# A change to a kernel

A Trainium2 kernel in Tile. Each change is traced through the code before it is run; then its result is given, and at the end why.

## The inputs

From the reference program:

~~~python
D_MODEL = 1024
BATCH = 1
SEQ = 512
DEPTH = 2
RMS_EPS = 1e-6
LN_EPS = 1e-5
MIX_WIDTH = D_MODEL
POOL_WIDTH = MIX_WIDTH // 2
POOL_WINDOWS = (2, 4, 8, 16)
POOL_GROUPS = len(POOL_WINDOWS)
POOL_GROUP_DIM = POOL_WIDTH // POOL_GROUPS
SSM_WIDTH = MIX_WIDTH - POOL_WIDTH
SSM_GROUP_DIM = 16
SSM_GROUPS = SSM_WIDTH // SSM_GROUP_DIM
SSM_STATE = 64
DT_MIN = 0.001
DT_MAX = 0.1
CONV_CHANNELS = D_MODEL
CONV_KERNEL = 31
N_EVEN = (DEPTH + 1) // 2
N_ODD = DEPTH // 2
HEAD_DIM = 64
D_FF = 2816
ROPE_THETA = 10000.0
NORM_EPS = 1e-6
NEG_INF = -1e30
A_HEADS = 4
A_VDIM = 2 * HEAD_DIM
A_OUT = A_HEADS * A_VDIM
A_QBLOCK = 128
A_SIZES = (2 * A_HEADS * HEAD_DIM, 2 * A_HEADS * HEAD_DIM, A_OUT)
A_COLS = sum(A_SIZES)
B_HEADS = 8
B_DIM = B_HEADS * HEAD_DIM
B_W_RANK = 64
B_A_RANK = 64
B_G_RANK = 128
B_GN_EPS = 64e-5
B_SIZES = (B_DIM, B_DIM, B_DIM, B_W_RANK, B_A_RANK, B_G_RANK)
B_COLS = sum(B_SIZES)
AB_COLS = A_COLS + B_COLS
C_HEADS = 8
C_KV_GROUPS = 2
CMP_BLOCK = 32
def setup_inputs(seed=0):
    out = dict(first_inputs(seed))
    for name, value in second_inputs(seed + 1).items():
        if name != "x":
            out[name + "_2"] = value
    return out
def setup_inputs(seed=0):
    import zlib
    import numpy as np
    out = dict(_drawn_inputs(seed))
    spreads = {}
    factors = {'ssm_a_re': 64.0,
     'conv_ln_b': 4.896,
     'ffa_norm_2': 4.165,
     'ffb_norm_2': 5.979,
     'diff_subln_2': 21.805,
     'rwkv_a0_2': 3.754,
     'rwkv_kk_2': 5.02,
     'rwkv_ka_2': 2.889,
     'rwkv_lnw_2': 33.538,
     'rwkv_lnb_2': 34.207,
     'nsa_pe_k_2': 64.0,
     'nsa_pe_v_2': 34.576,
     'mlstm_conv_b_2': 64.0,
     'mlstm_ig_b_2': 64.0,
     'mlstm_norm_2': 64.0,
     'final_norm_2': 7.474,
     'ssm_b_re': 2.973,
     'ssm_b_im': 2.998,
     'ssm_c_re': 2.967,
     'ssm_c_im': 2.964,
     'cd_w_in_2': 4.65,
     'cd_w_out_2': 3.624,
     'nsa_w1_k_2': 8.0,
     'nsa_w2_k_2': 8.0,
     'nsa_w1_v_2': 5.131,
     'nsa_w2_v_2': 3.847,
     'mlstm_conv_w_2': 8.0,
     'mlstm_fg_b_2': 8.0}
    for name, (base, spread) in spreads.items():
        noise = np.random.default_rng([zlib.crc32(name.encode()), seed]).standard_normal(out[name].shape)
        drawn = base * np.exp(spread * noise) if base else spread * noise
        out[name] = jnp.asarray(drawn.astype(out[name].dtype))
    for name, factor in factors.items():
        out[name] = (out[name] * factor).astype(out[name].dtype)
    return out
~~~

## The kernel

This version passes the check below. Parts that the changes do not touch are left out, as marked.

~~~python
import math
from contextlib import ExitStack
import numpy as np
import concourse.bass as bass
import concourse.tile as tile
from concourse import mybir
from concourse.masks import make_identity
F32 = mybir.dt.float32
F16 = mybir.dt.float16
AF = mybir.ActivationFunctionType
ALU = mybir.AluOpType
PSUM = bass.MemoryType.PSUM
DRAM = bass.MemoryType.DRAM
P = 128
T = 512
D = 1024
KD = D // P
FF = 2816
KF = FF // P
WS = 64.0
IWS = 1.0 / WS
FS = 16.0
NEG = -1e30
# ... lines 24 to 29 stand in the diff
def _chunks(w, cols, c=P):
    k = w.shape[0] // P
    w = w[:, cols].reshape(k, P, -1, c)
    return np.ascontiguousarray(w.transpose(2, 1, 0, 3)).reshape(-1, P, k * c)
def _pv(v):
    return np.ascontiguousarray(v.reshape(-1, P).T)
def _cols(*spans):
    return np.concatenate([np.arange(a, b) for a, b in spans])
def _layout(inp):
# ... lines 39 to 79 left out
    A = 1536
# ... lines 81 to 116 left out
def _consts():
# ... lines 118 to 136 left out
    o["c_cnt"] = np.broadcast_to(np.stack([1.0 / np.minimum(pos, w) for w in WINDOWS])[None], (P, 4, 16))
    blk = (p[:, None] // 64) == (p[None, :] // 64)
    o["c_bo"] = blk.astype(np.float32)
    o["c_bo2"] = (p[:, None] // 64 == np.arange(2)[None, :]).astype(np.float32)
    r, t64 = p[:, None] % 64, np.arange(64)[None, :]
# ... lines 142 to 148 stand in the diff
        self.tc, self.nc, self.A, self.out = tc, tc.nc, A, out
        self.taps = taps or {}
        nc = self.nc
        pool = lambda *a, **k: ctx.enter_context(tc.tile_pool(*a, **k))
        self.cp = pool(name="cp", bufs=1)
        self.wst = pool(name="wst", bufs=3)
        self.wsp = pool(name="wsp", bufs=3)
        self.hp = pool(name="hp", bufs=2)
        self.nk = pool(name="nk", bufs=2)
        self.rb = self.inv = self.fn = None
        self.stream = ""
        self.dr = pool(name="dr", bufs=1, space=DRAM)
        cp = self.cp
# ... lines 162 to 165 left out
        self.ident = cp.tile([P, P], F32, name="ident")
# ... lines 167 to 173 left out
    def const(self, pool, name, shape):
        t = pool.tile(shape, F32, name=name)
        self.nc.scalar.dma_start(t, self.A[name])
        return t
# ... lines 178 to 183 left out
    def aux(self):
        n = "a" + self.stream
        return self.pp.tile([P, T], F32, name=n, bufs=self.banks[n])
# ... lines 187 to 189 left out
    def small(self, shape, name, bufs=2):
        return self.nk.tile(shape, F32, name=name + self.stream, bufs=bufs)
# ... lines 192 to 194 left out
    def wload(self, src):
# ... lines 196 to 199 left out
        wh = self.wsp.tile([P, 1024], F16, name="wh")
        nc.scalar.activation(wh[:, :n], st[:, :n], AF.Copy, scale=WS)
# ... lines 202 to 207 stand in the diff
    def form1(self, src, kn, xh, xl):
        wh, wl = self.wload(src)
        ps = self.mm()
        for k in range(kn):
            s = slice(k * P, (k + 1) * P)
            self.nc.tensor.matmul(ps, wh[:, s], xh[:, k], start=(k == 0), stop=False)
            self.nc.tensor.matmul(ps, wh[:, s], xl[:, k], start=False, stop=False)
            self.nc.tensor.matmul(ps, wl[:, s], xh[:, k], start=False, stop=(k == kn - 1))
        return ps
    def form2(self, src, kn, xh, xl, dst, c=P):
        wh, wl = self.wload(src)
        wh = wh[:, :kn * c].rearrange("p (k c) -> p k c", k=kn)
        wl = wl[:, :kn * c].rearrange("p (k c) -> p k c", k=kn)
        ps = self.mm()[:, :4 * c].rearrange("p (t c) -> p t c", t=4)
        for t in range(4):
            s = slice(t * P, (t + 1) * P)
            for k in range(kn):
                self.nc.tensor.matmul(ps[:, t], xh[:, k, s], wh[:, k], start=(k == 0), stop=False)
                self.nc.tensor.matmul(ps[:, t], xh[:, k, s], wl[:, k], start=False, stop=False)
                self.nc.tensor.matmul(ps[:, t], xl[:, k, s], wh[:, k], start=False, stop=(k == kn - 1))
        self.nc.vector.tensor_tensor(dst, ps, self.rhoc.unsqueeze(2).to_broadcast([P, 4, c]), op=ALU.mult)
# ... lines 229 to 231 left out
        ps = self.aux()
# ... lines 233 to 239 left out
    def rstd(self, s, n, eps):
        nc = self.nc
        ps = self.aux()
# ... lines 243 to 245 left out
        nc.vector.tensor_scalar(r, ps[:, :4], 1.0 / n, eps, op0=ALU.mult, op1=ALU.add)
        return self.rows(self.pow(r, -0.5), range(4))
    def moments(self):
        nc = self.nc
# ... lines 250 to 256 stand in the diff
        ps = self.aux()
        for j in range(4):
            t = slice(j * P, (j + 1) * P)
            nc.tensor.matmul(ps[:, j:j + 1], s[:, t], self.ones, start=True, stop=False)
            nc.tensor.matmul(ps[:, j:j + 1], q[:, t], self.ones, start=False, stop=True)
        v = self.cp.tile([P, 4], F32, name="nv", bufs=4)
        nc.vector.tensor_scalar(v, ps[:, :4], 1.0 / D, 1e-6, op0=ALU.mult, op1=ALU.add)
# ... lines 264 to 270 stand in the diff
        nc = self.nc
        V = nc.vector
        g = self.norms[:, i]
        if self.fn is not None:
# ... lines 275 to 284 stand in the diff
                V.scalar_tensor_tensor(h, self.x[:, m], g[:, m:m + 1], self.rb, op0=ALU.mult, op1=ALU.mult)
            self.split(hh[:, m], hl[:, m], h, V if m >= 6 else None)
        v = self.moments()
        r = self.pow(v, -0.5)
        t = self.cp.tile([P, 4], F32, name="rhoc", bufs=2)
# ... lines 290 to 293 left out
        if self.fn is not None:
            R = self.rows(r, range(4))
# ... lines 296 to 303 left out
        self.rb = self.spread(r, "rb")
        inv = self.cp.tile([P, 4], F32, name="inv", bufs=2)
        nc.gpsimd.tensor_tensor(inv, v, self.plus[:, :4], op=ALU.pow)
        self.inv = inv
        return hh, hl
    def norm_out(self, i, dst):
# ... lines 310 to 321 stand in the diff
        with ExitStack() as c:
            self.psum(c, mm=6, a=2)
            fp = c.enter_context(self.tc.tile_pool(name="fp", bufs=1))
            fw = c.enter_context(self.tc.tile_pool(name="fw", bufs=2))
            hh, hl = self.norm(ni)
            fh = fp.tile([P, KF, T], F16, name="fh")
# ... lines 328 to 361 left out
        V = self.nc.vector
# ... lines 363 to 366 left out
        V.tensor_scalar(k, k, 12582912.0, None, op0=ALU.subtract)
# ... lines 368 to 373 left out
        V.tensor_scalar(k, k, 127.0, 8388608.0, op0=ALU.add, op1=ALU.mult)
        V.tensor_copy(ki, k)
        V.scalar_tensor_tensor(out, p, 1.0, ki.bitcast(F32), op0=ALU.add, op1=ALU.mult)
    def s5_params(self, sp, tp):
        nc, A = self.nc, self.A
        V, G = nc.vector, nc.gpsimd
        S = {}
# ... lines 381 to 386 left out
        sm = lambda n, *s: sp.tile([P] + list(s or (16,)), F32, name=n)
# ... lines 388 to 399 left out
        V.tensor_scalar(k, k, 12582912.0, None, op0=ALU.subtract)
# ... lines 401 to 410 left out
        cs = S["cs"] = sm("cs", 7, 16)
# ... lines 412 to 433 left out
        kr, ki, k1, k2 = sm("kr"), sm("ki"), sm("k1"), sm("k2")
# ... lines 435 to 452 left out
    def s5_tables(self, S, q, qp, tp):
        nc = self.nc
        V, G = nc.vector, nc.gpsimd
        R = {}
        gs = slice(4 * q, 4 * q + 4)
        pr, pi, bb = S["pr"], S["pi"], S["bb"]
        R["a8"] = qp.tile([P, 4, 64], F32, name="a8")
# ... lines 460 to 476 left out
        V.tensor_tensor(CR, pw(pr), cb(0), op=ALU.mult)
        G.tensor_tensor(w[0], pw(pi), cb(1), op=ALU.mult)
        V.tensor_sub(CR, CR, w[0])
        V.tensor_tensor(CI, pw(pi), cb(0), op=ALU.mult)
        G.tensor_tensor(w[1], pw(pr), cb(1), op=ALU.mult)
        f = lambda t: t.rearrange("p g j h -> p (g j h)")
        V.scalar_tensor_tensor(f(CI), f(CI), -1.0, f(w[1]), op0=ALU.mult, op1=ALU.subtract)
        ps = self.aux()[:, :P]
# ... lines 485 to 489 left out
        kt = tp.tile([P, P], F32, name="kt")
# ... lines 491 to 493 left out
        Tm = R["T"] = qp.tile([P, 8, P], F32, name="Tm")
# ... lines 495 to 515 left out
    def s5_scan(self, R, q, ud, yd, qp, ek):
        nc = self.nc
        V, G = nc.vector, nc.gpsimd
# ... lines 519 to 526 left out
        ps = self.aux().rearrange("p (r a b) -> p r a b", r=2, a=4)
        for part in range(2):
            for g in range(4):
                for h in range(2):
                    hs = slice(h * 64, (h + 1) * 64)
# ... lines 532 to 536 left out
        V.tensor_tensor(u[0], xr, ct, op=ALU.mult)
        V.tensor_tensor(u[1], xi, st, op=ALU.mult)
        V.tensor_tensor(u[2], xi, ct, op=ALU.mult)
        V.tensor_tensor(u[3], xr, st, op=ALU.mult)
# ... lines 541 to 556 left out
            nc.tensor.matmul(ps[:, g // 2], R["T"][:, g], Ug[:, g], start=True, stop=False)
# ... lines 558 to 567 left out
    def even(self):
        nc, A = self.nc, self.A
        V, G = nc.vector, nc.gpsimd
        with ExitStack() as c:
            open_ = lambda n, b=1: c.enter_context(self.tc.tile_pool(name=n, bufs=b))
# ... lines 573 to 579 left out
            vec = self.const(sp, "ev_vec", [P, 2, 4])
            hh, hl = self.norm(0)
            S = self.s5_params(sp, tp)
# ... lines 583 to 585 left out
            cs = lambda t: t.rearrange("p (c s) -> p c s", s=8)
            for m in range(4):
                ps = self.form1(A["ev_in"][m], KD, hh, hl)
                V.tensor_mul(uS[:, m].rearrange("p s c -> p c s"), cs(ps), cs(self.rho))
                nc.sync.dma_start(ud[m].rearrange("g h s c -> (g h) s c"), uS[:, m])
            ys = []
            self.stream = "q"
            for q in range(4):
# ... lines 594 to 601 stand in the diff
                G.memset(u[:, 0:16], 0.0)
                self.scaled(u[:, 16:], ps)
# ... lines 604 to 619 left out
                V.scalar_tensor_tensor(z, pp, vec[:, 0, g:g + 1], z, op0=ALU.mult, op1=ALU.mult)
                self.split(yh[:, g], yl[:, g], z)
            zs = []
            for i in range(4):
                ps = self.form1(A["ev_in"][12 + i], KD, hh, hl)
                z = sp.tile([P, T], F32, name=f"zs{i}")
# ... lines 626 to 633 stand in the diff
                self.split(vh[:, m], vl[:, m], v, V)
            tc8 = lambda t: t.rearrange("p (t c) -> p c t", t=8)
            for i in range(4):
                pv = self.form1(A["glu"][2 * i], 4, vh, vl)
                pg = self.form1(A["glu"][2 * i + 1], 4, vh, vl)
# ... lines 639 to 646 left out
    def odd(self):
        nc, A = self.nc, self.A
        V, G = nc.vector, nc.gpsimd
        with ExitStack() as c:
            open_ = lambda n, b=1: c.enter_context(self.tc.tile_pool(name=n, bufs=b))
# ... lines 652 to 655 left out
            vec = self.const(sp, "od_vec", [P, 3, 8])
            mo = sp.tile([P, P], F32, name="mo")
            G.memset(mo, 1.0 / D)
            hh, hl = self.norm(1)
            V.tensor_scalar(taps, taps, 0.5, None, op0=ALU.mult)
            cs, zs = [None] * 8, [None] * 8
            gs = [sp.tile([P, 32 + T], F32, name=f"g{i}") for i in range(8)]
# ... lines 663 to 673 left out
            def conv(i, nv):
                cv = cs[i] = sp.tile([P, T], F32, name=f"cv{i}")
                bias = vec[:, 0, i:i + 1]
# ... lines 677 to 705 left out
            nc.scalar.activation(m0, mean, AF.Copy, scale=2.0)
            for i in range(8):
                late(i)
            dm = self.aux()
            s = self.nk.tile([P, T], F32, name="nsum", bufs=1)
# ... lines 711 to 728 stand in the diff
                nc.scalar.activation(t, cs[m], AF.Silu, bias=vec[:, 2, m:m + 1])
                V.tensor_mul(t, t, zs[m])
                self.split(yh[:, m], yl[:, m], t)
            self.stream = ""
            self.project_out("od_out", yh, yl)
    def rope(self, tk, dst, src, cs, tag="swap"):
        nc = self.nc
        sw = tk.tile([P, T], F32, name="swap", tag=tag)
        for j in range(4):
            nc.sync.dma_start(sw[j * 32:(j + 1) * 32], src[(j ^ 1) * 32:(j ^ 1) * 32 + 32])
        nc.gpsimd.tensor_mul(dst, src, cs[:, 0])
        nc.gpsimd.tensor_mul(sw, sw, cs[:, 1])
# ... lines 741 to 753 stand in the diff
        cols = slice(i * P, (i + 1) * P)
        hs = (slice(0, 64), slice(64, 128))
        tt = lambda name: tk.tile([P, T], F32, name=name)
# ... lines 757 to 766 stand in the diff
        V.tensor_scalar(ld, ld, cd, cd, op0=ALU.mult, op1=ALU.add)
        lc = tt("tb")
# ... lines 769 to 771 left out
        nc.scalar.activation(px, ld, AF.Exp)
        pi = tt("tc")
# ... lines 774 to 819 stand in the diff
                for j in range(4):
                    ch = 4 * e + j
                    nc.tensor.matmul(ps[:, j * P:(j + 1) * P], BK[hs[hb], ch // 2, (ch % 2) * P:(ch % 2) * P + P],
                                     KR[hs[hb], :, ch * 64:ch * 64 + 64], start=True, stop=True)
# ... lines 824 to 827 left out
        Lb = wk.tile([64, 16, 16], F32, name="Lb")
        bd = self.dr.tile([8, 8, 16, 16], F32, name=f"bd{i}")
        for kb in range(8):
            q, e, n = slice(16 * kb, 16 * kb + 16), kb // 4, 16 * (kb % 4)
            src = SL[q].rearrange("p h (a e) t -> p (h a) e t", e=2)[:, :, e, n:n + 16]
            (nc.sync if kb % 2 else nc.scalar).dma_start(bd[:, kb].rearrange("u s t -> s u t"), src)
# ... lines 834 to 849 stand in the diff
            w = tmp[:, :n * m].rearrange("p (a b) -> p a b", a=n)
            V.tensor_tensor(w, Lb[:, j, m:].unsqueeze(2).to_broadcast([64, n, m]),
                            xb[:, j, :m].unsqueeze(1).to_broadcast([64, n, m]), op=ALU.mult)
            V.tensor_tensor(xb[:, m:, :m], xb[:, m:, :m], w, op=ALU.subtract)
        V.tensor_copy(Xb[:, 1], xb.rearrange("p i c -> p c i"))
        xd = self.dr.tile([2, 8, 8, 16, 16], F32, name=f"xd{i}")
        for a in range(2):
            (nc.sync if a else nc.scalar).dma_start(xd[a].rearrange("u k r c -> (u k) (r c)"), Xb[:, a])
        for kb in range(8):
# ... lines 859 to 864 stand in the diff
            ps = c8(self.aux())
            for hb, pr, e, u in units:
                nc.tensor.matmul(ps[hs[e], u], SL[hs[e], hb, 2 * pr + e], X[hs[e], 0, u], start=True, stop=True)
            V.tensor_mul(Tt, ps, K["inv"][:, lv].unsqueeze(1).to_broadcast([P, 8, 64]))
            if lv == 0:
# ... lines 870 to 873 left out
            for hb, pr, e, u in units:
                nc.tensor.matmul(p2[hs[e], u], Tt[hs[e], u], X[hs[e], 1, u], start=True, stop=True)
            if lv == 0:
                V.tensor_sub(X[:, 0], X[:, 0], ps)
            V.tensor_sub(X[:, 1], X[:, 1], p2)
        ps = c8(self.aux())
# ... lines 880 to 899 stand in the diff
            pr, e, cc = ch // 2, ch % 2, slice(ch * 64, ch * 64 + 64)
            o = hs[e]
            un = Un[o, pr].rearrange("p h b -> p (h b)")
            if S is None:
                V.tensor_scalar(UV[o, ch], un, -1.0, None, op0=ALU.mult)
# ... lines 905 to 908 left out
            if ch < 7:
# ... lines 910 to 915 left out
                for b in hs:
                    if S is None:
                        V.tensor_scalar(n[b, b], ps[b, b], pcn[b, ch:ch + 1], None, op0=ALU.mult)
                    else:
                        V.scalar_tensor_tensor(n[b, b], ps[b, b], pcn[b, ch:ch + 1], d[b, b], op0=ALU.mult, op1=ALU.add)
            for hb, b in enumerate(hs):
                nc.tensor.matmul(py[b, cc], UV[:, ch, b], SA[:, hb, ch], start=(ch == 0), stop=False)
# ... lines 923 to 943 stand in the diff
            nc.tensor.matmul(ps[:, 2 * j:2 * j + 2], s[:, j * P:(j + 1) * P], bo2, start=True, stop=True)
# ... lines 945 to 951 stand in the diff
            nc.tensor.transpose(ps[:, j * P:(j + 1) * P], rb[:, 2 * j:2 * j + 2].rearrange("p a b -> p (a b)"), self.ident)
        return ps
    def diff_head(self, h, K, dk, yh, yl, q, k, vt):
        nc = self.nc
        V, G = nc.vector, nc.gpsimd
        o = dk.tile([P, 4, P], F32, name="do")
        ss = dk.tile([P, 4], F32, name="dss")
# ... lines 959 to 966 stand in the diff
                ps = self.aux()[:, :n]
                nc.tensor.matmul(ps, q[b, qt * P:(qt + 1) * P], k[b, :n], start=True, stop=True)
                pe.append(self.soft(dk, ps, mask, n, mx[:, cp:cp + 1], ls[:, cp:cp + 1], tag=f"pe{cp}"))
            V.reciprocal(ls, ls)
            V.tensor_mul(ls[:, 1:2], ls[:, 1:2], K["lamf"])
            G.tensor_scalar(pe[1][:, :n], pe[1][:, :n], ls[:, 1:2], None, op0=ALU.mult)
            V.scalar_tensor_tensor(pe[0][:, :n], pe[0][:, :n], ls[:, 0:1], pe[1][:, :n], op0=ALU.mult, op1=ALU.subtract)
            ps = self.aux()
            for kt in range(qt + 1):
# ... lines 976 to 986 stand in the diff
        V.tensor_mul(o, o, r.unsqueeze(2).to_broadcast([P, 4, P]))
# ... lines 988 to 994 stand in the diff
        nc, A = self.nc, self.A
        V, G = nc.vector, nc.gpsimd
        with ExitStack() as c:
            open_ = lambda n, b=1: c.enter_context(self.tc.tile_pool(name=n, bufs=b))
# ... lines 999 to 1001 left out
            tk = open_("m_t")
            wk = open_("m_w")
            dk = open_("m_d")
            K = {}
            K["vec"] = self.const(sp, "rk_vec", [P, 7, 4])
            mu = self.const(sp, "ab_mu", [P, 14])
            K["bo"] = self.const(sp, "c_bo", [P, P])
# ... lines 1009 to 1015 stand in the diff
            K["causal"] = self.const(sp, "c_causal", [P, T])
            cs = self.const(sp, "c_rope", [P, 2, T])
            sub = self.const(sp, "subln", [P, 1])
            lam = sp.tile([64, 4], F32, name="lam")
            nc.scalar.dma_start(lam, A["lam"])
# ... lines 1021 to 1023 left out
            hh, hl = self.norm(4)
            for n, j in (("w0h", 0), ("a0h", 1)):
                K[n] = sp.tile([P, 4], F32, name=n)
                V.tensor_scalar(K[n], K["vec"][:, j], 0.5, None, op0=ALU.mult)
# ... lines 1028 to 1037 left out
            le = sp.tile([P, 2], F32, name="le")
            nc.scalar.activation(le, ps[:, :2], AF.Exp)
            K["lamf"] = sp.tile([P, 1], F32, name="lamf")
# ... lines 1041 to 1056 stand in the diff
                    shifted(ps, n, t)
                    if n == 0:
                        nc.scalar.activation(K["wa"][0:64], t[0:64], AF.Tanh)
                        V.tensor_copy(K["wa"][64:128], t[64:128])
                    else:
                        nc.scalar.activation(K["gs"], t, AF.Tanh, scale=0.5)
# ... lines 1063 to 1092 stand in the diff
        V = nc.vector
        g32 = K["g32"]
        pi, pf = self.aux(), self.aux()
        for t in range(4):
            nc.tensor.transpose(pi[0:4, t * P:(t + 1) * P], g32[:, t, 24:28], self.ident)
# ... lines 1098 to 1103 left out
        nc.scalar.activation(e, e, AF.Exp, scale=-1.0)
        V.tensor_scalar(e, e, 1.0, None, op0=ALU.add)
        nc.scalar.activation(e, e, AF.Ln)
        V.scalar_tensor_tensor(x, x, 0.0, e, op0=ALU.min, op1=ALU.subtract)
        one = r4("gone", "raw")
        V.memset(one, 1.0)
        V.tensor_tensor_scan(b, one, x, 0.0, op0=ALU.mult, op1=ALU.add)
# ... lines 1111 to 1114 left out
        ps = self.aux()
# ... lines 1116 to 1122 left out
    def compress(self, s, K, sp, cw, zt):
        nc, A = self.nc, self.A
        V, G = nc.vector, nc.gpsimd
        zs = cw.tile([P, 2, T], F32, name="zst")
        for g in range(2):
            gs = slice(g * 64, g * 64 + 64)
# ... lines 1129 to 1138 left out
        ps = self.acc()
# ... lines 1140 to 1151 left out
        V.tensor_scalar(u, u, 0.044715, 1.0, op0=ALU.mult, op1=ALU.add)
        V.tensor_mul(u, u, x)
        nc.scalar.activation(u, u, AF.Tanh, scale=math.sqrt(2.0 / math.pi))
        hid = t("ch")
        V.scalar_tensor_tensor(hid, u, 1.0, x, op0=ALU.add, op1=ALU.mult)
        ps = self.aux()
        if s == "k":
# ... lines 1159 to 1163 left out
            cs = self.const(cw, "c_rope_c", [P, 2, 31])
# ... lines 1165 to 1181 left out
    def nsa_pair(self, i, K, nk, yh, yl, q):
        nc = self.nc
        V, G = nc.vector, nc.gpsimd
        g = i // 2
        o = nk.tile([P, 4, P], F32, name="no")
        for qt in range(4):
            n = (qt + 1) * P
            for hb in range(2):
# ... lines 1190 to 1192 left out
                mx = nk.tile([P, 3], F32, name="nmx", bufs=2)
                ls = nk.tile([P, 3], F32, name="nls", bufs=2)
                po = self.acc()
                for j in range(3):
                    ps = self.aux()
                    if j == 0:
                        m, mask, keys = 31, K["cmpm"][:, qt], K["kcmp"][b, g * 31:g * 31 + 31]
                    else:
                        m, mask = n, K["causal"][:, 384 - qt * P:512]
# ... lines 1202 to 1205 left out
                    at = nk.tile([P, 4, P], F32, name="nat")
# ... lines 1207 to 1228 left out
        ps = self.aux()
        for qt in range(4):
            nc.tensor.transpose(ps[:, qt * P:(qt + 1) * P], o[:, qt], self.ident)
        self.split(yh[:, i], yl[:, i], ps, V)
    def mlstm_head(self, h, K, ms, yh, yl):
        nc = self.nc
        V, G = nc.vector, nc.gpsimd
        b = slice((h % 2) * 64, (h % 2) * 64 + 64)
        q, k, tg, vt = K["qk"][h // 2], K["qk"][2 + h // 2], K["tg"], K["dv"]
# ... lines 1238 to 1270 left out
        for t in range(4):
            sq = ms.tile([P, P], F32, name="msq")
# ... lines 1273 to 1275 left out
        ps = self.aux()
# ... lines 1277 to 1281 left out
    def mix1(self):
        nc, A = self.nc, self.A
        V, G = nc.vector, nc.gpsimd
        with ExitStack() as c:
            open_ = lambda n, b=1: c.enter_context(self.tc.tile_pool(name=n, bufs=b))
# ... lines 1287 to 1290 left out
            nk = open_("x_n", 2)
# ... lines 1292 to 1295 left out
            K["valid"] = self.const(sp, "c_valid", [P, 1])
            self.rot = self.const(sp, "c_rot", [P, P])
            cs = self.const(sp, "c_rope", [P, 2, T])
            cwt = self.const(sp, "ml_cw", [P, 4, 4])
            K["mv"] = self.const(sp, "ml_vec", [P, 2, 4])
# ... lines 1301 to 1308 stand in the diff
                zt = nk.tile([P, T], F32, name="sm")
                self.scaled(zt, dense(4 + j))
                K[s + "cmp"] = self.compress(s, K, sp, cw, zt)
            for j, n in enumerate(("ks", "kw")):
                s = nk.tile([P, T], F32, name="sm")
# ... lines 1314 to 1334 left out
                s = nk.tile([P, T], F32, name="sm")
# ... lines 1336 to 1339 left out
            def qk(n):
                ps = dense(n)
                raw = ms.tile([P, 4 + T], F32, name="raw")
# ... lines 1343 to 1374 left out
    def run(self, segs=SEGS):
        for s in segs:
            if s == "fn":
                self.fn = 2
            elif s == "out":
                with ExitStack() as c:
                    self.psum(c, a=2)
                    self.norm_out(9, self.out)
            elif s.startswith("ff"):
                self.ffn(s[2:], {"a0": 3, "b0": 5, "a1": 6, "b1": 8}[s[2:]])
            else:
                getattr(self, s)()
def kernel(**inputs):
# ... lines 1388 to 1401 left out
    got = np.asarray(r.results[0]["out_0"])
    return np.ascontiguousarray(got.transpose(1, 0, 2).reshape(D, T).T)[None]
~~~

## The check

Each version is built for the chip and then run in the instruction-level simulator with its race detector on. The run must end, and the outputs must be finite and agree with the reference within bounds. A version can fail by a data race, a semaphore race, a deadlock, NaN or inf, wrong values, a read of memory that it has not written, or a refusal by the build. The simulator fills memory that was never written with NaN and refuses most reads of bytes that still belong to an earlier tile. Tile gives a tile its slot at its first write; tiles of one tag take their slots in the order in which the code first writes them, while other ready work may be reordered; a deadlock over slots is found when the kernel is built.

## Change 1, to the kernel above

~~~diff
--- before.py
+++ after.py
@@ -24,6 +24,7 @@
 WINDOWS = (2, 4, 8, 16)
 LAM_INIT = 0.8 - 0.6 * math.exp(0.0)
 AB_ORDER = (0, 1, 2, 3, 4, 14, 15, 5, 6, 7, 16, 17, 8, 9, 10, 18, 19, 11, 12, 13, 20, 21)
+HIGH = 0
 CONV = (31, 0, 31, 0, 31, 0, 31, 16)
 FIRST, LAST = (0, 1, 2, 4), (3, 6, 5, 7)
 SEGS = ("even", "odd", "fn", "ffa0", "mix0", "ffb0", "ffa1", "mix1", "ffb1", "out")
@@ -142,7 +143,6 @@
     o["c_rkm"] = np.concatenate([r < t64, r <= t64], 1)
     o["c_inv"] = np.concatenate([
         (r // (2 * w) == t64 // (2 * w)) & (r // w % 2 == 1) & (t64 // w % 2 == 0) for w in (16, 32)], 1)
-    o["c_eye"] = np.broadcast_to(np.eye(16).reshape(1, 256), (64, 256))
     return {k: np.ascontiguousarray(np.asarray(v, np.float32)) for k, v in o.items()}
 class Net:
     def __init__(self, ctx, tc, A, out, taps=None):
@@ -202,6 +202,8 @@
         wl = self.wsp.tile([P, 1024], F16, name="wl")
         nc.vector.scalar_tensor_tensor(wl[:, :n], st[:, :n], WS, wh[:, :n], op0=ALU.mult, op1=ALU.subtract)
         return wh, wl
+    def parts(self, name):
+        return self.hp.tile([P, KD, T // 2], F32, name=name).bitcast(F16)
     def split(self, hi, lo, src, eng=None):
         self.nc.scalar.activation(hi, src, AF.Copy)
         (eng or self.nc.gpsimd).tensor_sub(lo, src, hi)
@@ -250,7 +252,7 @@
         s = self.nk.tile([P, T], F32, name="nsum", bufs=1)
         nc.scalar.activation(s, self.x[:, 0], AF.Square)
         for m in range(1, KD):
-            q = self.nk.tile([P, T], F32, name="nsq")
+            q = self.nk.tile([P, T], F32, name="nsq", bufs=3)
             nc.scalar.activation(q, self.x[:, m], AF.Square)
             if m < KD - 1:
                 nc.vector.tensor_add(s, s, q)
@@ -264,7 +266,7 @@
         return v
     def spread(self, r, name):
         ps = self.rows(r, range(4))
-        t = self.cp.tile([P, T], F32, name=name, bufs=2)
+        t = self.cp.tile([P, T], F32, name=name)
         self.nc.scalar.activation(t, ps, AF.Copy)
         return t
     def norm(self, i):
@@ -275,10 +277,10 @@
             gg = self.cp.tile([P, KD], F32, name="gg")
             V.tensor_mul(gg, g, self.norms[:, self.fn])
             g = gg
-        hh = self.hp.tile([P, KD, T], F16, name="hh")
-        hl = self.hp.tile([P, KD, T], F16, name="hl")
+        hh = self.parts("hh")
+        hl = self.parts("hl")
         for m in range(KD):
-            h = self.nk.tile([P, T], F32, name="nh")
+            h = self.nk.tile([P, T], F32, name="nh", tag="nsq", bufs=3)
             if self.rb is None:
                 V.tensor_scalar(h, self.x[:, m], g[:, m:m + 1], None, op0=ALU.mult)
             else:
@@ -310,12 +312,12 @@
         nc = self.nc
         R = self.rows(self.pow(self.moments(), -0.5), range(4))
         for m in range(KD):
-            o = self.nk.tile([P, T], F32, name="nh")
+            o = self.nk.tile([P, T], F32, name="nh", tag="nsq", bufs=3)
             nc.vector.scalar_tensor_tensor(o, self.x[:, m], self.norms[:, i, m:m + 1], R, op0=ALU.mult, op1=ALU.mult)
             (nc.sync if m % 2 else nc.scalar).dma_start(dst[:, m], o)
-    def project_out(self, name, yh, yl):
+    def project_out(self, name, yh, yl, k0=0, k1=KD):
         for m in range(KD):
-            ps = self.form1(self.A[name][m], KD, yh, yl)
+            ps = self.form1(self.A[name][m, :, k0 * P:k1 * P], k1 - k0, yh[:, k0:k1], yl[:, k0:k1])
             self.nc.vector.scalar_tensor_tensor(self.x[:, m], ps, IWS, self.x[:, m], op0=ALU.mult, op1=ALU.add)
     def ffn(self, tag, ni):
         nc = self.nc
@@ -594,8 +596,8 @@
                 R = self.s5_tables(S, q, qp, tp)
                 ys.append(self.s5_scan(R, q, ud, yd, qp, ek))
             self.stream = ""
-            yh = self.hp.tile([P, KD, T], F16, name="hh")
-            yl = self.hp.tile([P, KD, T], F16, name="hl")
+            yh = self.parts("hh")
+            yl = self.parts("hl")
             for g in range(4):
                 ps = self.form1(A["ev_in"][4 + g], KD, hh, hl)
                 u = ek.tile([P, 16 + T], F32, name="up", bufs=1)
@@ -626,8 +628,8 @@
                 self.scaled(z, ps)
                 nc.scalar.activation(z, z, AF.Silu)
                 zs.append(z)
-            vh = self.hp.tile([P, KD, T], F16, name="hh")
-            vl = self.hp.tile([P, KD, T], F16, name="hl")
+            vh = self.parts("hh")
+            vl = self.parts("hl")
             for m in range(4):
                 v = ys[m].rearrange("p t c -> p (t c)")
                 V.scalar_tensor_tensor(v, uS[:, m].rearrange("p t c -> p (t c)"), vec[:, 1, m:m + 1], v, op0=ALU.mult, op1=ALU.add)
@@ -711,18 +713,18 @@
             for n, m in enumerate(FIRST + LAST):
                 V.tensor_sub(cs[m], cs[m], m0)
                 nc.tensor.matmul(dm, mo, cs[m], start=(n == 0), stop=(n == 7))
-                q = s if n == 0 else self.nk.tile([P, T], F32, name="nsq")
+                q = s if n == 0 else self.nk.tile([P, T], F32, name="nsq", bufs=3)
                 nc.scalar.activation(q, cs[m], AF.Square)
                 if n:
                     V.tensor_add(s, s, q)
-            q = self.nk.tile([P, T], F32, name="nsq")
+            q = self.nk.tile([P, T], F32, name="nsq", bufs=3)
             nc.scalar.activation(q, dm, AF.Square)
             V.scalar_tensor_tensor(s, q, -8.0, s, op0=ALU.mult, op1=ALU.add)
             for m in range(8):
                 V.tensor_sub(cs[m], cs[m], dm)
             R = self.rstd(s, D, 1e-5)
-            yh = self.hp.tile([P, KD, T], F16, name="hh")
-            yl = self.hp.tile([P, KD, T], F16, name="hl")
+            yh = self.parts("hh")
+            yl = self.parts("hl")
             for m in range(8):
                 V.scalar_tensor_tensor(cs[m], cs[m], vec[:, 1, m:m + 1], R, op0=ALU.mult, op1=ALU.mult)
                 t = ok.tile([P, T], F32, name="lt")
@@ -741,13 +743,12 @@
         nc.vector.tensor_add(dst, dst, sw)
     def soft(self, tk, ps, mask, n, mx, ls, tag="sp"):
         nc = self.nc
-        sm = tk.tile([P, T], F32, name="sm")
-        nc.vector.tensor_tensor_reduce(sm[:, :n], ps, mask, 1.0, -3e38, ALU.add, ALU.max, accum_out=mx)
+        pe = tk.tile([P, T], F32, name=tag, bufs=2)
+        nc.vector.tensor_tensor_reduce(pe[:, :n], ps, mask, 1.0, -3e38, ALU.add, ALU.max, accum_out=mx)
         nc.vector.tensor_scalar(mx, mx, -0.125, None, op0=ALU.mult)
-        pe = tk.tile([P, T], F32, name=tag)
-        nc.scalar.activation(pe[:, :n], sm[:, :n], AF.Exp, bias=mx, scale=0.125, accum_out=ls)
+        nc.scalar.activation(pe[:, :n], pe[:, :n], AF.Exp, bias=mx, scale=0.125, accum_out=ls)
         return pe
-    def rwkv_pair(self, i, K, sp, tk, wk, yh, yl, r, k, v):
+    def rwkv_prepare(self, i, K, sp, tk, wk, r, k, v):
         nc = self.nc
         V, G = nc.vector, nc.gpsimd
         vec = K["vec"]
@@ -757,10 +758,10 @@
         c4 = lambda t: t.rearrange("p (a b) -> p a b", a=4)
         c8 = lambda t: t.rearrange("p (a b) -> p a b", a=8)
         pairs = lambda t: t.rearrange("p (a e b) -> p a e b", a=4, e=2)
-        lora = wk.tile([P, 2, P], F32, name="lora", bufs=2)
-        nc.scalar.dma_start(lora, self.A["lora"][:, :, cols])
-        ps = self.aux()
-        nc.tensor.matmul(ps, lora[0:64, 0], K["wa"][0:64], start=True, stop=True)
+        lora = wk.tile([P, P], F32, name="lora")
+        nc.scalar.dma_start(lora, self.A["lora"][:, 0, cols])
+        ps = self.aux()
+        nc.tensor.matmul(ps, lora[0:64], K["wa"][0:64], start=True, stop=True)
         ld = tt("ta")
         nc.scalar.activation(ld, ps, AF.Tanh, scale=0.5, bias=K["w0h"][:, i:i + 1])
         cd = -0.5 * math.exp(-0.5)
@@ -774,46 +775,32 @@
         nc.scalar.activation(pi, lc, AF.Exp, scale=-1.0)
         pt = lc
         nc.scalar.activation(pt, lc, AF.Exp)
-        pcn = sp.tile([P, 8], F32, name="pcn", bufs=2)
+        pcn = sp.tile([P, 8], F32, name="pcn", bufs=3)
         V.tensor_copy(pcn, pt[:, 63::64])
         sq = tt("td")
         nc.scalar.activation(sq, k, AF.Square, scale=vec[:, 2, i:i + 1])
-        R = self.rstd2(sq, K["bo2"], 1.0, 1e-12)
+        rb = wk.tile([P, 8, 64], F32, name="nrb", tag="Tt")
+        R = self.rstd2(sq, K["bo2"], 1.0, 1e-12, rb)
         kk = tt("td")
         V.scalar_tensor_tensor(kk, k, vec[:, 2, i:i + 1], R, op0=ALU.mult, op1=ALU.mult)
-        KR = sp.tile([P, 2, T], F32, name="KR")
+        KR = K["buf"]("KR", i).rearrange("p (a b) -> p a b", a=2)
         V.tensor_mul(KR[:, 0], kk, px)
         G.tensor_mul(KR[:, 1], r, pt)
         ps = self.aux()
-        nc.tensor.matmul(ps, lora[64:128, 0], K["wa"][64:128], start=True, stop=True)
+        nc.tensor.matmul(ps, lora[64:128], K["wa"][64:128], start=True, stop=True)
         a = tt("ta")
         nc.scalar.activation(a, ps, AF.Tanh, scale=0.5, bias=K["a0h"][:, i:i + 1])
         V.tensor_scalar(a, a, 0.5, 0.5, op0=ALU.mult, op1=ALU.add)
         V.tensor_mul(kk, kk, a)
-        BK = sp.tile([P, 4, 256], F32, name="BK")
+        BK = K["buf"]("BK", i).rearrange("p (a b) -> p a b", a=4)
         for e in range(2):
             V.tensor_mul(BK[:, :, e * 192:e * 192 + 64], pairs(kk)[:, :, e], pairs(pi)[:, :, e])
         V.tensor_scalar(a, a, vec[:, 3, i:i + 1], K["ka1"][:, i:i + 1], op0=ALU.mult, op1=ALU.add)
         G.tensor_mul(k, k, a)
         V.tensor_mul(BK[:, :, 64:192], c4(k), c4(pi))
         V.scalar_tensor_tensor(r, r, vec[:, 4, i:i + 1], k, op0=ALU.mult, op1=ALU.mult)
-        ps = self.aux()
-        nc.tensor.matmul(ps, K["bo"], r, start=True, stop=True)
-        bv = sp.tile([P, T], F32, name="bv", bufs=2)
-        V.tensor_mul(bv, ps, v)
-        UV = sp.tile([P, 8, P], F32, name="UV")
-        ps = c4(self.aux())
-        for ch in range(8):
-            nc.tensor.matmul(ps[hs[1 - ch % 2], ch // 2], c8(v)[:, ch], self.ident, start=True, stop=True)
-        for e in range(2):
-            nc.scalar.activation(UV[hs[1 - e], e::2], ps[hs[1 - e]], AF.Copy)
-        tq = sp.tile([P, 4, P], F32, name="tq")
-        ps = self.aux()
-        for j in range(4):
-            nc.tensor.transpose(ps[:, j * P:(j + 1) * P], KR[:, 0, j * P:(j + 1) * P], self.ident)
-        nc.scalar.activation(tq, c4(ps), AF.Copy)
-        SL = sp.tile([P, 2, 8, 64], F32, name="SL")
-        SA = sp.tile([P, 2, 8, 64], F32, name="SA")
+        SL = K["buf"]("SL", i).rearrange("p (h c t) -> p h c t", h=2, c=8)
+        SA = K["buf"]("SA", i).rearrange("p (h c t) -> p h c t", h=2, c=8)
         for hb in range(2):
             for e in range(2):
                 ps = self.aux()
@@ -834,16 +821,10 @@
         nc.sync.dma_start(Lb, bd.rearrange("u k s t -> (u k) s t"))
         X = sp.tile([P, 2, 8, 64], F32, name="XY")
         G.memset(X, 0.0)
-        tb = sp.tile([P, 8, P], F32, name="tbk")
-        for e in range(2):
-            ps = self.aux()
-            for j in range(4):
-                nc.tensor.transpose(ps[:, j * P:(j + 1) * P],
-                                    BK[:, 2 * e + j // 2, (j % 2) * P:(j % 2) * P + P], self.ident)
-            nc.scalar.activation(tb[:, 4 * e:4 * e + 4], c4(ps), AF.Copy)
         Xb = wk.tile([64, 2, 16, 16], F32, name="Xb")
         xb = Xb[:, 0]
-        V.tensor_copy(xb, K["eye"])
+        G.memset(xb, 0.0)
+        G.memset(xb.rearrange("p a b -> p (a b)")[:, 0::17], 1.0)
         tmp = wk.tile([64, 64], F32, name="xtmp", bufs=2)
         for j in range(15):
             n, m = 15 - j, j + 1
@@ -859,6 +840,30 @@
             q, n = slice(16 * kb, 16 * kb + 16), 16 * (kb % 4)
             (nc.sync if kb % 2 else nc.scalar).dma_start(
                 X[q, :, :, n:n + 16].rearrange("p a u c -> p (a u) c"), xd[:, :, kb].rearrange("a u r c -> r (a u) c"))
+        ps = self.aux()
+        nc.tensor.matmul(ps, K["bo"], r, start=True, stop=True)
+        bv = sp.tile([P, T], F32, name="bv", bufs=2)
+        V.tensor_mul(bv, ps, v)
+        UV = K["buf"]("UV", i).rearrange("p (c t) -> p c t", c=8)
+        ps = c4(self.aux())
+        for ch in range(8):
+            nc.tensor.matmul(ps[hs[1 - ch % 2], ch // 2], c8(v)[:, ch], self.ident, start=True, stop=True)
+        for e in range(2):
+            nc.scalar.activation(UV[hs[1 - e], e::2], ps[hs[1 - e]], AF.Copy)
+        tb = K["buf"]("tb", i).rearrange("p (c t) -> p c t", c=8)
+        for e in range(2):
+            ps = self.aux()
+            for j in range(4):
+                nc.tensor.transpose(ps[:, j * P:(j + 1) * P],
+                                    BK[:, 2 * e + j // 2, (j % 2) * P:(j % 2) * P + P], self.ident)
+            nc.scalar.activation(tb[:, 4 * e:4 * e + 4], c4(ps), AF.Copy)
+        return dict(i=i, pcn=pcn, KR=KR, bv=bv, UV=UV, tb=tb, SL=SL, SA=SA, X=X)
+    def rwkv_solve(self, R, K, sp, wk):
+        nc = self.nc
+        V = nc.vector
+        hs = (slice(0, 64), slice(64, 128))
+        c8 = lambda t: t.rearrange("p (a b) -> p a b", a=8)
+        SL, X, KR, UV = (R[n] for n in ("SL", "X", "KR", "UV"))
         units = [(hb, pr, e, 4 * hb + pr) for hb in range(2) for pr in range(4) for e in range(2)]
         for lv in range(2):
             Tt = wk.tile([P, 8, 64], F32, name="Tt")
@@ -880,20 +885,35 @@
         for hb, pr, e, u in units:
             r_ = hs[1 - e]
             nc.tensor.matmul(ps[hs[e], u], SL[r_, hb, 2 * pr + e], UV[r_, 2 * pr + e, hs[hb]], start=True, stop=True)
-        lv = sp.tile([P, 8, 64], F32, name="lv", tag="BK")
+        lv = wk.tile([P, 8, 64], F32, name="lv", tag="Tt")
         nc.scalar.activation(lv, ps, AF.Copy)
         ps = c8(self.aux())
         for hb, pr, e, u in units:
             nc.tensor.matmul(ps[hs[e], u], X[hs[e], 1, u], lv[hs[e], u], start=True, stop=True)
         Un = sp.tile([P, 4, 2, 64], F32, name="Un")
         nc.scalar.activation(Un, ps.rearrange("p (h a) b -> p a h b", h=2), AF.Copy)
+        tq = sp.tile([P, 4, P], F32, name="tq")
+        ps = self.aux()
+        for j in range(4):
+            nc.tensor.transpose(ps[:, j * P:(j + 1) * P], KR[:, 0, j * P:(j + 1) * P], self.ident)
+        nc.scalar.activation(tq, ps.rearrange("p (a b) -> p a b", a=4), AF.Copy)
         WT = sp.tile([P, 4, 2, 64], F32, name="WT")
         pe = [c8(self.aux()) for _ in range(2)]
         for hb, pr, e, u in units:
             nc.tensor.matmul(pe[e][hs[hb], pr], tq[hs[e], pr, hs[hb]], X[hs[e], 1, u], start=True, stop=True)
         for e in range(2):
             nc.scalar.activation(WT[:, :, e], pe[e][:, 0:4], AF.Copy)
-        self.stream = "x"
+        R.update(Un=Un, WT=WT)
+    def rwkv_chain(self, R, K, sp, tk, wk, yh, yl):
+        nc = self.nc
+        V, G = nc.vector, nc.gpsimd
+        vec = K["vec"]
+        hs = (slice(0, 64), slice(64, 128))
+        tt = lambda name: tk.tile([P, T], F32, name=name)
+        i, pcn, KR, bv, UV, SA, tb, Un, WT = (
+            R[n] for n in ("i", "pcn", "KR", "bv", "UV", "SA", "tb", "Un", "WT"))
+        g2 = wk.tile([P, P], F32, name="g2")
+        nc.scalar.dma_start(g2, self.A["lora"][:, 1, i * P:(i + 1) * P])
         py = self.acc()
         S = None
         for ch in range(8):
@@ -923,21 +943,22 @@
             if S is not None:
                 nc.tensor.matmul(py[:, cc], S, KR[:, 1, cc], start=False, stop=(ch == 7))
             S = n
-        y = tt("pa")
+        y = sp.tile([P, T], F32, name="y", tag="tq")
         nc.scalar.activation(y, py, AF.Copy)
         ps = self.aux()
         nc.tensor.matmul(ps, K["bo"], y, start=True, stop=True)
         V.scalar_tensor_tensor(y, ps, -1.0 / 64, y, op0=ALU.mult, op1=ALU.add)
-        sq = tt("pb")
+        sq = self.nk.tile([P, T], F32, name="nsq", bufs=3)
         nc.scalar.activation(sq, y, AF.Square)
-        R = self.rstd2(sq, K["bo2"], 1.0 / 64, 64e-5)
+        rb = self.nk.tile([P, 8, 64], F32, name="nrb", tag="nsum", bufs=1)
+        R = self.rstd2(sq, K["bo2"], 1.0 / 64, 64e-5, rb)
         V.scalar_tensor_tensor(y, y, vec[:, 5, i:i + 1], R, op0=ALU.mult, op1=ALU.mult)
         V.scalar_tensor_tensor(y, y, vec[:, 6, i:i + 1], bv, op0=ALU.add, op1=ALU.add)
         ps = self.aux()
-        nc.tensor.matmul(ps, lora[:, 1], K["gs"], start=True, stop=True)
+        nc.tensor.matmul(ps, g2, K["gs"], start=True, stop=True)
         V.tensor_mul(y, y, ps)
         self.split(yh[:, 4 + i], yl[:, 4 + i], y, V)
-    def rstd2(self, s, bo2, scale, eps):
+    def rstd2(self, s, bo2, scale, eps, rb):
         nc = self.nc
         ps = self.aux()
         for j in range(4):
@@ -945,7 +966,6 @@
         r = self.small([P, 8], "nr")
         nc.vector.tensor_scalar(r, ps[:, :8], scale, eps, op0=ALU.mult, op1=ALU.add)
         r2 = self.pow(r, -0.5, 8)
-        rb = self.nk.tile([P, 8, 64], F32, name="nrb", tag="nsum", bufs=1)
         nc.scalar.activation(rb, r2.unsqueeze(2).to_broadcast([P, 8, 64]), AF.Copy)
         ps = self.aux()
         for j in range(4):
@@ -959,8 +979,8 @@
         for qt in range(4):
             n = (qt + 1) * P
             mask = K["causal"][:, 384 - qt * P:512]
-            mx = dk.tile([P, 2], F32, name="mx")
-            ls = dk.tile([P, 2], F32, name="ls")
+            mx = dk.tile([P, 2], F32, name="mx", bufs=2)
+            ls = dk.tile([P, 2], F32, name="ls", bufs=2)
             pe = []
             for cp in range(2):
                 b = slice(cp * 64, cp * 64 + 64)
@@ -976,11 +996,11 @@
                 nc.tensor.transpose(ps[:, kt * P:(kt + 1) * P], pe[0][:, kt * P:(kt + 1) * P], self.ident)
             at = dk.tile([P, 4, P], F32, name="at", bufs=2)
             nc.scalar.activation(at[:, :qt + 1], ps[:, :n].rearrange("p (a b) -> p a b", b=P), AF.Copy)
-            ps = self.aux()[:, :P]
+            ps = self.aux()
+            ps, sq = ps[:, :P], ps[:, P:2 * P]
             for kt in range(qt + 1):
-                nc.tensor.matmul(ps, at[:, kt], vt[:, kt, h * P:(h + 1) * P], start=(kt == 0), stop=(kt == qt))
+                nc.tensor.matmul(ps, at[:, kt], vt[:, kt], start=(kt == 0), stop=(kt == qt))
             V.tensor_copy(o[:, qt], ps)
-            sq = dk.tile([P, P], F32, name="dsq")
             nc.scalar.activation(sq, o[:, qt], AF.Square, accum_out=ss[:, qt:qt + 1])
         V.tensor_scalar(ss, ss, 1.0 / P, 1e-6, op0=ALU.mult, op1=ALU.add)
         r = self.pow(ss, -0.5)
@@ -988,7 +1008,7 @@
         ps = self.aux()
         for qt in range(4):
             nc.tensor.transpose(ps[:, qt * P:(qt + 1) * P], o[:, qt], self.ident)
-        y = dk.tile([P, T], F32, name="sm")
+        y = o.rearrange("p a b -> p (a b)")
         nc.scalar.activation(y, ps, AF.Copy, scale=K["sub"])
         self.split(yh[:, h], yl[:, h], y)
     def mix0(self):
@@ -1009,7 +1029,6 @@
             K["bo2"] = self.const(sp, "c_bo2", [P, 2])
             K["rkm"] = self.const(sp, "c_rkm", [P, P]).rearrange("p (w t) -> p w t", w=2)
             K["inv"] = self.const(sp, "c_inv", [P, P]).rearrange("p (l c) -> p l c", l=2)
-            K["eye"] = self.const(sp, "c_eye", [64, 256]).rearrange("p (a b) -> p a b", a=16)
             K["S"] = [sp.tile([P, P], F32, name=f"S{j}") for j in range(4)]
             for t in K["S"]:
                 G.memset(t, 0.0)
@@ -1041,16 +1060,28 @@
             V.scalar_tensor_tensor(K["lamf"], le[:, 0:1], LAM_INIT, le[:, 1:2], op0=ALU.add, op1=ALU.subtract)
             K["wa"] = sp.tile([P, T], F32, name="wa")
             K["gs"] = sp.tile([P, T], F32, name="gs")
-            yh = self.hp.tile([P, KD, T], F16, name="hh")
-            yl = self.hp.tile([P, KD, T], F16, name="hl")
-            vt = sp.tile([P, 4, T], F32, name="vt")
+            yh = self.parts("hh")
+            yl = self.parts("hl")
             got = {}
             def shifted(ps, n, dst):
-                raw = tk.tile([P, 1 + T], F32, name="raw")
+                raw = tk.tile([P, 1 + T], F32, name="raw", bufs=2)
                 G.memset(raw[:, 0:1], 0.0)
                 self.scaled(raw[:, 1:], ps)
                 G.tensor_sub(dst, raw[:, :T], raw[:, 1:])
                 V.scalar_tensor_tensor(dst, dst, mu[:, n:n + 1], raw[:, 1:], op0=ALU.mult, op1=ALU.add)
+            def pairs(i):
+                self.stream = "r"
+                R[i] = self.rwkv_prepare(i, K, sp, tk, wk, got[i, 0], got[i, 1], got[i, 2])
+                for n in ((), (0,), (1,), (2, 3))[i]:
+                    self.stream = "r"
+                    self.rwkv_solve(R[n], K, sp, wk)
+                    self.stream = "x"
+                    self.rwkv_chain(R[n], K, sp, tk, wk, yh, yl)
+                    if n == 1:
+                        for m in range(KD):
+                            nc.sync.dma_start(self.x[:, m], xd[:, m])
+                self.stream = "d"
+            R = {}
             def take(n, ps):
                 if n < 2:
                     t = tk.tile([P, T], F32, name="ta")
@@ -1063,30 +1094,44 @@
                         V.tensor_scalar(K["gs"], K["gs"], 0.5, 0.5, op0=ALU.mult, op1=ALU.add)
                 elif n < 14:
                     i, j = divmod(n - 2, 3)
-                    d = tk.tile([P, T], F32, name="rkv"[j] + "t", bufs=1)
+                    d = tk.tile([P, T], F32, name="rkv"[j] + "t", bufs=2)
                     shifted(ps, n, d)
                     got[i, j] = d
                     if j == 2:
-                        self.stream = "r"
-                        self.rwkv_pair(i, K, sp, tk, wk, yh, yl, got[i, 0], got[i, 1], got[i, 2])
-                        self.stream = "d"
+                        with self.tc.high_priority(HIGH):
+                            pairs(i)
                 else:
                     h, j = divmod(n - 14, 2)
-                    s = dk.tile([P, T], F32, name="sm")
+                    s = tk.tile([P, 1 + T], F32, name="raw", bufs=2)[:, :T]
                     self.scaled(s, ps)
-                    d = dk.tile([P, T], F32, name="qr" if j == 0 else "kr")
-                    self.rope(dk, d, s, cs, "pe1")
+                    d = dk.tile([P, T], F32, name="qr" if j == 0 else "kr", bufs=2)
+                    self.rope(dk, d, s, cs)
                     got["qk"[j]] = d
                     if j == 1:
-                        self.diff_head(h, K, dk, yh, yl, got["q"], got["k"], vt)
-            def run(a, b):
-                for n in range(a, b):
-                    take(AB_ORDER[n], self.form1(A["ab_in"][n], KD, hh, hl))
-            run(0, 5)
-            for i in range(4):
-                self.form2(A["ab_v"][i], KD, hh, hl, vt[:, :, i * P:(i + 1) * P])
-            run(5, 22)
-            self.project_out("ab_out", yh, yl)
+                        self.diff_head(h, K, dk, yh, yl, got["q"], got["k"], got["v"])
+            xd = self.dr.tile([P, KD, T], F32, name="xd_")
+            for m in range(KD):
+                nc.scalar.dma_start(xd[:, m], self.x[:, m])
+            names = ("KR", "SA", "UV", "tb")
+            flat = lambda t: t.rearrange("p a b -> p (a b)")
+            own = {n: sp.tile([P, 1024], F32, name=n) for n in names + ("KR2", "BK", "SL", "SL1")}
+            lent = {}
+            for j, n in enumerate(names):
+                lent[n, 1] = flat(self.x[:, 2 * j:2 * j + 2])
+                lent[n, 3] = flat((hh, hl)[j // 2][:, 4 * (j % 2):4 * (j % 2) + 4]).bitcast(F32)
+            lent["KR", 2], lent["SL", 1], lent["SL", 3] = own["KR2"], own["SL1"], own["SL1"]
+            K["buf"] = lambda n, i: lent.get((n, i), own[n])
+            for j, n in enumerate(AB_ORDER):
+                if n < 14:
+                    take(n, self.form1(A["ab_in"][j], KD, hh, hl))
+                else:
+                    i = (n - 14) // 2
+                    if n % 2:
+                        got["v"] = dk.tile([P, 4, P], F32, name="vt", bufs=2)
+                        self.form2(A["ab_v"][i], KD, hh, hl, got["v"])
+                    take(n, self.form1(A["ab_in"][j], KD, hh, hl))
+            self.project_out("ab_out", yh, yl, 0, 4)
+            self.project_out("ab_out", yh, yl, 4, 8)
             self.stream = ""
     def mlstm_gates(self, K, sp, ms):
         nc = self.nc
@@ -1301,8 +1346,8 @@
             K["gb"] = self.const(sp, "ml_gb", [4, 2])
             self.stream = "n"
             hh, hl = self.norm(7)
-            yh = self.hp.tile([P, KD, T], F16, name="hh")
-            yl = self.hp.tile([P, KD, T], F16, name="hl")
+            yh = self.parts("hh")
+            yl = self.parts("hl")
             K["qk"], K["og"] = [], []
             dense = lambda n: self.form1(A["cd_in"][n], KD, hh, hl)
             for j, s in enumerate("kv"):
~~~

### Trace

1. Hunks in order.
 - `HIGH = 0` is added; `c_eye` goes from the constants.
 - `parts` gives `[P, 8, 256]` F32 tiles bitcast to F16, under tags `hh`, `hl`.
 - `nsq` gets three slots and `nh` joins that tag; `rb` in `spread` drops to one slot.
 - `project_out` takes a range `k0:k1`.
 - `even`, `odd` and `mix1` use `parts`.
 - `soft` works in place in `pe`, two slots.
 - `rwkv_pair` becomes `rwkv_prepare`, `rwkv_solve`, `rwkv_chain`; KR, BK, SL, SA, UV and tb come from `K["buf"]`. `lv` and `nrb` use tag `Tt`, `y` uses tag `tq`; the identity in `xb` is made by two memsets.
 - `diff_head` puts the squares in PSUM columns 128:256, reuses `o` as `y`, and takes a `vt` per head.
 - `mix0` spills `self.x` to `xd_`, lends `x`, `hh` and `hl` as buffers, runs `pairs(i)`, then projects in two halves.

2. `parts`: 8 × 256 F32 are 8192 bytes per partition, equal to 8 × 512 F16. The bitcast last dimension becomes 512, so `hh[:, m]` is as before. This closes.

3. `spread` with one slot: does the old `rb` have a reader after the new one's first write? `norm` reads `self.rb` in its m loop, before `self.spread(r, "rb")`. The new tile needs only `ps`, from `rows`, so the old one can be released. `nh` tiles are read by `split` and end there; three `nsq` slots turn over.

4. Identity: `G.memset(xb, 0.0)`, then `[:, 0::17]` over 256 elements gives 0, 17, ..., 255, the 16 diagonal entries. Both are GpSimd writes to SBUF at the same partitions, so each Q7 core overwrites only its own partitions. Legal and complete.

5. `soft`: the Vector reduce writes `pe[:, :n]`, then the activation reads and writes the same elements in place, with `mx` as its bias. Tile's dependency on `pe` orders them. The later reads stay within `:n`.

6. `diff_head`: `ps` is columns 0:128 and `sq` columns 128:256 of one bank. ScalarE may write F32 to PSUM. The Trainium skill's page "PSUM — Partial Sum Buffer" requires engines kept apart by bank and quadrant; the matmuls, `V.tensor_copy(o[:, qt], ps)` and the Square are all accesses to one tile, and Tile serializes same-bank pairs of two engines within a tensor. `y` overwrites `o` after the transposes have read it, because the activation reads their `ps`. `vt` is `[P, 4, P]` and `form2` fills all of it; `vt[:, kt]` fits.

7. Does the single-named `XY` tile deadlock? Its pool's opening line is left out; take one slot. The order is prepare 0, prepare 1, solve 0, chain 0. X1's memset waits for the last read of X0, the WT matmuls of solve 0. Solve 0 takes `Tt`, `Un`, `tq`, `WT` and aux banks. The `Tt` tag was last held by pair 1's `nrb`, whose reader is a transpose before X1. Pair 1's `bo`, UV and tb blocks after X1 do not read X1. Nothing in solve 0 waits on X1, so no cycle appears.

8. `Tt`: `lv` follows the second level's `Tt`, last read by the `p2` matmuls. `y` on tag `tq` comes in chain, after solve's last read of `tq`. `bv` has two slots: bv0 and bv1 live, and bv2 comes after chain 0. `pcn` has three. All turn over.

9. Lent `x`: pair 1 has KR=`x[:,0:2]`, SA=`x[:,2:4]`, UV=`x[:,4:6]`, tb=`x[:,6:8]`, each 1024 F32. All eight planes are spilled to `xd_` before any `take`. Within `pairs(2)`, chain 1 ends and `if n == 1` copies all eight back, before `project_out`. Reads of `self.x` between? The form and head code shown reads none. The tile dependencies order spill, write, read and restore.

10. Own buffers: pair 0 uses KR, SA, UV, tb, SL and BK. Pair 1 shares only BK, whose last reads are the tb transposes and SL/SA matmuls of prepare 0. Pair 2 uses `KR2` and own SA, UV, tb, SL after chain 0. Pair 3 uses `SL1`, whose pair 1 contents end in solve 1, inside `pairs(2)`. BK's columns 0:64, 192:256 and 64:192 cover 256. This closes.

11. Lent `hh` and `hl`: `lent[n, 3] = flat((hh, hl)[j // 2][:, 4 * (j % 2):4 * (j % 2) + 4]).bitcast(F32)`. Pair 3 has KR=`hh[:,0:4]`, SA=`hh[:,4:8]`, UV=`hl[:,0:4]`, tb=`hl[:,4:8]`; that is all of both operands. Is any form still to read them? `AB_ORDER` ends `11, 12, 13, 20, 21`. For n = 13, `divmod(11, 3)` is (3, 2), so position 19 calls `pairs(3)`.

12. Positions 20 and 21 follow. Position 20, n = 20, evaluates `self.form1(A["ab_in"][20], KD, hh, hl)`. Position 21 first runs `self.form2(A["ab_v"][3], KD, hh, hl, got["v"])`, then another `form1`. Does `high_priority(HIGH)` change this? It affects scheduling priority; the forms are traced after pair 3's writes, so Tile makes them read the new bytes. `norm(4)` is not run again, and no line restores `hh` or `hl`. The first trips are sound: at n = 7 pair 1 writes only `x`, and at n = 10 pair 2 writes `KR2` and own tiles. Only the last trip breaks.

13. What do the forms read? F32 words of KR, SA, UV and tb taken as F16 pairs. The low half of each word is mantissa bits, and an F16 with exponent field 31 is Inf or NaN: about 1 in 32 for arbitrary low bits. A form contracts 8 × 128 rows, so an even column has about 1024 such `hh` values; the chance that none is non-finite is negligible. KR alone supplies 512 of them. On a chip these products would make q, k and v of head 3 NaN or Inf, and through softmax and `split(yh[:, 3], ...)` they would reach `project_out` and `x`. The memory is written and belongs to the same tile, so no uninitialized-read check applies.

14. `project_out` in two halves: `A[name][m, :, 0:512]` and `512:1024` with four planes each; both add to `x` after its restore. `g2` is loaded with `lora[:, 1, i*P:(i+1)*P]`, as its matmul needs. Neither adds a fault.

15. Weighing: the spill and restore of `x`, and the single `XY` slot, close. The overwriting of `hh`/`hl` before positions 20 and 21 happens on every schedule. Its first visible effect is expected to be NaN or Inf in head 3's projections; finite wrong values would need improbable bit patterns. The forecast is non-finite values.

Verdict before the run: it produces NaN or inf (chance of passing: 4 in 100).

### Result

The version produced NaN or inf.

~~~text
NonfiniteError: hh_6502 has 980 nan elements, 1.495361328125%
~~~

## Trying a fix

Steps 11 to 13 found it: 980 NaN at 1.495% means 65,536 elements, one 128 × 512 F16 plane of `hh`, near the 1 in 64 expected. Pair 3 must start after position 21; deferring `pairs(3)` keeps the loan and weight order.

~~~diff
--- before.py
+++ after.py
@@ -1098,5 +1098,5 @@
                     shifted(ps, n, d)
                     got[i, j] = d
-                    if j == 2:
+                    if j == 2 and i < 3:
                         with self.tc.high_priority(HIGH):
                             pairs(i)
@@ -1131,4 +1131,6 @@
                         self.form2(A["ab_v"][i], KD, hh, hl, got["v"])
                     take(n, self.form1(A["ab_in"][j], KD, hh, hl))
+            with self.tc.high_priority(HIGH):
+                pairs(3)
             self.project_out("ab_out", yh, yl, 0, 4)
             self.project_out("ab_out", yh, yl, 4, 8)
~~~

All forms on `hh` and `hl` are now traced before `pairs(3)`, so its writes wait for their reads. Pair 3's r, k and v tiles live through head 3 on tags that no later pair needs; no tile is added. `self.x` is still restored in `pairs(2)`, and the second projection follows chain 3. What remains is a fault in the last pair that the NaN hid, or a changed slot order; neither is apparent. Chance of passing: 85 in 100.

The patched version passed the check.

The passing run confirms that the non-finite operand is gone once `pairs(3)` follows every form on `hh` and `hl`; the patched version was not run on a chip. The patch cures the fault and keeps the loan. It gives up issuing `rwkv_solve` and `rwkv_chain` of pair 2 before head 3 in code order, although neither touches the two operands. The try is too strict in "Pair 3 must start after position 21": only its writes to the lent `hh` and `hl`, the first of which is `V.tensor_mul(KR[:, 0], kk, px)`, must follow the forms that read them.

## Why change 1 failed

An operand's storage may be lent only after its last reader in code order, unless its values are put back before the next reader, as those of `x` are: Tile keeps the order of the accesses, so a later read gets the new bytes. The rule comes from the code's own order of calls. Before the change, KR, SA, UV and tb (then `tbk` and without lending) had tiles of their own in `sp`, so pair 3 could not touch `hh` or `hl`. A chip would read the same overwritten operands and compute head 3 wrongly (not run).

The trace in hindsight. The forecast was right and the cause is the real one. Steps 11 to 13 decided it.

Step 15 is false in "Its first visible effect is expected to be NaN or Inf in head 3's projections": the message names the operand `hh` itself, not a projection.

Three smaller points are false and do not touch the cause. Step 1 puts `nrb` on tag `Tt`, which holds in `rwkv_prepare` only; in `rwkv_chain` it is on `nsum`. Step 3 says that `nh` tiles are read by `split`; in `norm_out` a `dma_start` reads them. Step 12 says that at n = 7 "pair 1 writes only `x`"; it also writes `BK`, `SL1` and further tiles, none of which is `hh` or `hl`.

The patched version keeps the spill and restore of `x` and the `XY` tile, so those closures hold in the simulator. Step 7 assumed one slot for `XY` because the pool's opening line is left out.

To carry over. When a change lends a live operand's storage to another stage, list every later reader of the operand in the order of the driving list, through its last entries, and see that each comes before the loan or after a restore, because Tile orders the accesses but does not preserve the old values.
